# A change to a kernel

A Trainium2 kernel in raw Bass. Each change is traced through the code before it is run; then its result is given, and at the end why.

## The inputs

From the reference program:

~~~python
D_MODEL = 1024
BATCH = 1
SEQ = 512
DEPTH = 1
N_MEM = 256
CONV_CH = D_MODEL
CONV_WIDTH = 31
N_HEADS = 8
HEAD_DIM = D_MODEL // N_HEADS
ATTN_W = N_HEADS * HEAD_DIM
IDX_HEADS = 8
IDX_DIM = 64
TOPK_MAX = 256
Q_BLOCK = 128
X_HEADS = 4
X_HEAD_DIM = 128
X_W = X_HEADS * X_HEAD_DIM
D_FF = 4 * D_MODEL
EPS = 1e-6
IN_SIZES = (CONV_CH, CONV_CH, ATTN_W, ATTN_W, ATTN_W, IDX_HEADS * IDX_DIM, IDX_DIM, IDX_HEADS, D_MODEL, D_MODEL)
IN_WIDTH = sum(IN_SIZES)
ML_HEADS = 4
ML_QK = 64
ML_V = 128
ML_CONV = 4
ML_CHUNK = 64
MLA_HEADS = 8
MLA_NOPE = 64
MLA_ROPE = 32
MLA_V = 64
MLA_Q_RANK = 256
MLA_KV_RANK = 128
ROPE_THETA = 10000.0
D_FF_2 = 4 * D_MODEL
ML_WIDTH = ML_HEADS * ML_V
MLA_WIDTH = MLA_HEADS * MLA_V
MIX_WIDTH = ML_WIDTH + MLA_WIDTH
QK_COLS = 2 * ML_HEADS * ML_QK
GATE_COLS = 2 * ML_HEADS
IN_WIDTH_2 = QK_COLS + 2 * ML_WIDTH + GATE_COLS + MLA_Q_RANK + MLA_KV_RANK + MLA_ROPE
_drawn_inputs = setup_inputs
def setup_inputs(seed=0):
    out = dict(first_inputs(seed))
    for name, value in second_inputs(seed + 1).items():
        if name != "x":
            out[name + "_2"] = value
    return out
def setup_inputs(seed=0):
    import zlib
    import numpy as np
    out = dict(_drawn_inputs(seed))
    spreads = {}
    factors = {'norm_mix_g': 3.359,
     'b_gate': 8.0,
     'conv_ln_g': 5.128,
     'conv_ln_b': 5.342,
     'norm_x_g': 8.0,
     'norm_mem_g': 8.0,
     'conv_b_2': 15.195,
     'q_norm_2': 7.379,
     'kv_norm_2': 2.695,
     'norm_ffn_g': 4.187,
     'ml_head_norm_2': 7.511}
    for name, (base, spread) in spreads.items():
        noise = np.random.default_rng([zlib.crc32(name.encode()), seed]).standard_normal(out[name].shape)
        drawn = base * np.exp(spread * noise) if base else spread * noise
        out[name] = jnp.asarray(drawn.astype(out[name].dtype))
    for name, factor in factors.items():
        out[name] = (out[name] * factor).astype(out[name].dtype)
    return out
~~~

## The kernel

This version passes the check below. Parts that the changes do not touch are left out, as marked.

~~~python
from contextlib import ExitStack
import numpy as np
import concourse.bass as bass
from concourse import mybir
ALU = mybir.AluOpType
ACT = mybir.ActivationFunctionType
AX = mybir.AxisListType
F32 = mybir.dt.float32
F32R = mybir.dt.float32r
I32 = mybir.dt.int32
P = 128
D = 1024
# ... lines 13 to 33 left out
HALVES = 6
UPS = 4 * HALVES
BY_ORDER = ("L11", "S1", "S3", "S2", "L22", "L12", "S4")
SLOT = {name: n for n, name in enumerate(BY_ORDER)}
LEFT = ("L11", "L21", "L22", "L12")
SLOT["L21"] = SLOT["S1"]
M1, M5, M7, M6, M4, M2, M3 = range(7)
# ... lines 41 to 44 left out
def done_before(s, g):
    return (PARTS_DONE * HALVES + KB) * s + PARTS_DONE * g
def evac_before(s, g):
    return (PARTS_DONE * HALVES + WHOLE_STEPS + 1 + 2 * KB) * s + PARTS_DONE * g
def added_at(s, i):
    return evac_before(s, HALVES) + WHOLE_STEPS + 1 + (2 - s) * (i + 1)
def evens_first(s, g):
    return s == 1 and g < 2
def b_before(s, g):
    return (10 * HALVES + KB) * s + 10 * g
# ... lines 55 to 59 left out
def sum_at(s, j, n):
    g, p = j // 4, j // 2 % 2
    if evens_first(s, g):
        return 8 * (HALVES * s + g) + (p + n if n == 1 else 1 + 3 * p + n)
    return 8 * (HALVES * s + g) + 4 * p + n
# ... lines 65 to 135 left out
squares_added ssq_added ssqg_added start_hi start_ready start_scaled stat_ready stat_root tap_done
topk_step uq_out vm_rows wi_copied wi_turned x2_done x2_gained apart_hi apart_lo dn_sum dn_done dn_evac b_sum b_cast b_ready y_pool y_scaled y_written half_done half_rooted half_sums part_sq part_ssq qk_tanh post_tree post_sq first_w first_x
# ... lines 138 to 158 left out
def program(nc, stream, xT, memT, cols_in, consts_in, pos_in, out):
    with ExitStack() as ctx:
# ... lines 161 to 236 left out
        dn_raw = at("dn_raw", [P, 7, 1024], G0)
# ... lines 238 to 307 left out
        x_landed = [sem(f"x{i}_and_{name}_landed") for i, name in enumerate(LEFT)]
        dn_landed, LANDED_X, APART = x_landed, 16, 1
        x_again = sem("x_landed_again")
        out_landed = sem("out_landed")
        sems = {n: sem(n) for n in SEMAPHORES.split()}
        block = ctx.enter_context(nc.Block())
        def w_slot(t, slot, k, n=P):
            return t[:, slot, k * n:(k + 1) * n]
# ... lines 316 to 351 left out
        def _(sp):
# ... lines 353 to 366 left out
            def left(s, g, which):
                q = HALVES * s + g
                for name, last in zip(LEFT, (M1, M5, M4, M2)):
                    if name not in which:
                        continue
                    if g > 0:
                        sp.wait_ge(sems["dn_done"], done_before(s, g - 1) + 2 * (last + 1))
                    elif s == 0:
# ... lines 375 to 377 left out
                    sp.dma_start(dn_raw[:, SLOT[name], :], stream[CHUNKS + 4 * q + LEFT.index(name)]
                                 ).then_inc(dn_landed[LEFT.index(name)], 16)
# ... lines 380 to 387 left out
            left(0, 0, ("L11", "L21"))
            ring(CH["FF1"])
            left(0, 0, ("L22", "L12"))
            for c in range(CH["FF1"] + 1, CH["FF1"] + 4):
                ring(c)
            for g in range(HALVES):
                if g > 0:
                    left(0, g, LEFT)
                for j in range(4):
                    ring(CH["FF1"] + 4 * (g + 1) + j)
            for c in range(CH["FF1"] + UPS + 4, CH["FF2"] + 4):
                ring(c)
            left(1, 0, LEFT)
            for c in range(CH["FF2"] + 4, CH["FF2"] + 10):
                ring(c)
            left(1, 1, LEFT)
            for c in range(CH["FF2"] + 10, CH["FF2"] + 12):
                ring(c)
            for g in range(2, HALVES):
                left(1, g, LEFT)
                for j in range(4):
                    ring(CH["FF2"] + 4 * (g + 1) + j)
            for c in range(CH["FF2"] + UPS + 4, CHUNKS):
                ring(c)
            vector_adds = [j for j in range(KB) if j not in POOL_ADDS]
            for h in range(2):
                t = slice(h * HT, h * HT + HT)
                for i in range(KB):
                    if i in POOL_ADDS:
                        sp.wait_ge(sems["y_pool"], h * len(POOL_ADDS) + POOL_ADDS.index(i) + 1)
                    else:
                        sp.wait_ge(sems["y_written"], h * len(vector_adds) + vector_adds.index(i) + 1)
                    sp.dma_start(out[:, i, t], y_out[:, i, t]).then_inc(out_landed, 16)
            sp.wait_ge(out_landed, 16 * 2 * KB)
        @block.gpsimd
        def _(pool):
            nc.gpsimd.memset(conv_in[:, :, 0:PAD], 0.0).then_inc(sems["pad_zeroed"], 1)
            def remainder(c, j):
# ... lines 426 to 434 stand in the diff
                        pool.wait_ge(sems["dn_sum"], 4 * q + 3)
                    elif name == "L22":
                        pool.wait_ge(sems["dn_sum"], 4 * q + 2)
                    elif name in ("S2", "L12"):
                        pool.wait_ge(sems["dn_sum"], 4 * q + 4)
                    nc.gpsimd.tensor_tensor(dn_rest[:, n, :], dn_raw[:, n, :], dn_top[n].bitcast(F32), ALU.subtract
                                            ).then_inc(sems["apart_lo"], 1)
            last = CH["FF2"] // RING
            mix = CH["WO"] // RING
            spare = slice(NOPE + ROPE, P)
            def first_remainder(half, done):
                t = slice(half * T, half * T + T)
                nc.gpsimd.tensor_tensor(w_lo[:, 0, t], w_raw[:, 0, t], w_hi[:, 0, t].bitcast(F32), ALU.subtract
                                        ).then_inc(done, 1)
            pool.wait_ge(sems["apart_hi"], 1)
            first_remainder(0, sems["apart_lo"])
            pool.wait_ge(w_hi_done, 1)
            first_remainder(1, w_lo_done)
            pool.wait_ge(w_lo_done, RING)
            with pool.Fori(1, CH["FF1"] // RING) as i:
                for j in range(RING):
                    remainder(RING * i + j, j)
            for c in range(CH["FF1"] // RING * RING, CH["FF1"] + 4):
                remainder(c, c % RING)
            for g in range(HALVES):
                rest(0, g)
                for c in range(CH["FF1"] + 4 * (g + 1), CH["FF1"] + 4 * (g + 2)):
                    remainder(c, c % RING)
            for c in range(CH["FF1"] + UPS + 4, CH["CQ"] // RING * RING):
                remainder(c, c % RING)
            pool.wait_ge(sems["pv_done"], 4 * MLA_G)
            pool.wait_ge(w_lo_done, CH["CQ"] // RING * RING)
            nc.gpsimd.memset(qh[spare, :, :], 0.0).then_inc(sems["qk_rows_zeroed"], 1)
            pool.wait_ge(sems["qk_rows_zeroed"], 1)
# ... lines 469 to 488 left out
            def ml_lo(h):
# ... lines 490 to 492 left out
                nc.gpsimd.tensor_tensor(mix_lo[h], hml[:, h % 2, :], mix_hi[h].bitcast(F32), ALU.subtract
# ... lines 494 to 526 left out
            rest(1, 0, ("L11",))
# ... lines 528 to 532 left out
            for g in range(2, HALVES):
# ... lines 534 to 545 left out
        def _(pe):
# ... lines 547 to 552 left out
            def bank_free(o, first=None):
                if (o if first is None else first) >= DVE_FROM + RING:
                    pe.wait_ge(evac_dve, o - RING + 1 - DVE_FROM)
                elif first is not None or RING <= o <= DVE_FROM:
                    pe.wait_ge(evac_act, o - RING + 1)
            def chunk(c, slot, o, bank, hi, lo, width=T, ready=None, base=0, first=None, ks=range(KB)):
# ... lines 559 to 562 left out
                for k in ks:
                    if ready is not None:
                        pe.wait_ge(ready, base + k + 1)
                    m = three(ps[bank][:, 0:width], w_slot(w_hi, slot, k), w_slot(w_lo, slot, k),
# ... lines 567 to 569 left out
            def stage(name, n, hi, lo, width=T, ready=None, base=0):
                c0, o0 = CH[name], O[name]
                if n <= RING:
                    for j in range(n):
                        chunk(c0 + j, (c0 + j) % RING, o0 + j, (o0 + j) % RING, hi, lo, width,
                              ready if j == 0 else None, base)
                    return
                with pe.Fori(0, n // RING) as i:
                    for j in range(RING):
                        chunk(RING * i + c0 + j, (c0 + j) % RING, RING * i + (o0 + j), (o0 + j) % RING,
                              hi, lo, width, ready if j == 0 else None, base, first=o0 + j)
            def token_major(c0, o0, blocks, hi, lo, ready=None, base=0, beside=None, first=0):
                for t in range(first, RING):
                    slot = (c0 + t) % RING
                    for b in range(blocks):
# ... lines 585 to 590 left out
                        for kk in range(2):
                            k = 2 * t + kk
                            if ready is not None and b == 0:
                                pe.wait_ge(ready, base + k + 1)
                            o = ps[(o0 + b) % RING][:, :]
                            xh, xl = hi[:, k, b * P:(b + 1) * P], lo[:, k, b * P:(b + 1) * P]
                            wh, wl = w_slot(w_hi, slot, kk, T), w_slot(w_lo, slot, kk, T)
# ... lines 598 to 678 left out
                    pe.wait_ge(w_lo_done if kk else sems["apart_lo"], 1)
# ... lines 680 to 688 left out
            token_major(CH["V"], O["V"], TB, xu_hi, xu_lo, sems["start_ready"], 0, x_scales(0, (3, 2)), first=1)
            token_major(CH["V"] + 4, O["V"] + 4, TB, xu_hi, xu_lo, beside=x_scales(1, (0, 0)))
            stage("KI", 1, a_hi, a_lo, T, sems["start_ready"], KB)
            for j in range(4):
# ... lines 693 to 699 left out
                elif j == 2:
# ... lines 701 to 703 left out
            def mem_sums():
                pe.wait_ge(sems["mem_added"], 3)
                pe.wait_ge(sems["stat_root"], 1)
# ... lines 707 to 715 left out
            def mem_values(t, b):
# ... lines 717 to 730 left out
                elif b == MB - 1:
                    m.then_inc(chunk_done, 1)
            for n in range(3 * IDX_HEADS):
# ... lines 734 to 745 left out
                elif n % 3 < MB:
# ... lines 747 to 787 left out
            def x_hook(n):
                if n in X_FILLED:
                    quarter = 2 * 4 + X_FILLED.index(n)
# ... lines 791 to 794 left out
            def x_score(G, qb, o):
                h = G - X_G
                pe.wait_ge(evac_dve, O["QX"] + h + 1 - DVE_FROM)
                if h == 0 and qb < 2:
                    pe.wait_ge(sems["stat_root"], 3)
                return mm(o, qxT[:, h, qb * P:(qb + 1) * P], kxT[:, h, :])
            attend(X_G, XH, x_score, lambda G, kb: vx[:, kb, (G - X_G) * P:(G - X_G + 1) * P], x_hook)
            for j in range(XH):
                c = CH["OX"] + j
                pe.wait_ge(w_lo_done, c + 1)
                for r in range(2):
                    o = O["OX"] + 2 * j + r
                    bank_free(o)
                    for k in range(XH):
                        if j == 0 and r == 0:
                            pe.wait_ge(sems["o_ready"], X_G + k + 1)
                        m = three(ps[o % RING][:, :], w_slot(w_hi, c % RING, r * XH + k),
                                  w_slot(w_lo, c % RING, r * XH + k), xo_hi[:, k, :], xo_lo[:, k, :],
                                  k == 0, k == XH - 1)
                    if r == 0:
                        m.then_inc(sems["ox_first"], 1)
                m.then_inc(chunk_done, 1)
            def ff_up(s, j, ks=range(KB), ready=None, base=0):
                c, o = ff_chunk_at(s, j), ff_out_at(s, j)
                g = j // 4
                if g > 0 and ks[0] == 0 and up_bank(s, j) < RING:
                    pe.wait_ge(sems["dn_evac"], evac_before(s, min(g, HALVES) - 1) + 2 * (M4 + 1))
                chunk(c, c % RING, o if up_bank(s, j) < RING else None, up_bank(s, j), a_hi, a_lo, T, ready, base, ks=ks)
            def product(s, g, n, x, banks):
                q = HALVES * s + g
                pe.wait_ge(sems["apart_lo"], APART + PRODUCTS * q + n + 1)
                for h in range(2):
                    o = ps[banks[h]][:, :]
                    for p in range(2):
                        t = slice(h * P, h * P + P)
                        xh, xl = f7_hi[:, p, x, t], f7_lo[:, p, x, t]
                        wh, wl = dn_top[n][:, p * T:p * T + T], dn_rest[:, n, p * T:p * T + T]
                        mm(o, xh, wh, p == 0, False)
                        mm(o, xh, wl, False, False)
                        m = mm(o, xl, wh, False, p == 1)
                    m.then_inc(sems["dn_done"], 1)
# ... lines 836 to 842 stand in the diff
                product(s, g, M1, E1, (4, 5))
                if g > 0:
                    pe.wait_ge(sems["dn_evac"], evac)
                elif s == 1:
                    pe.wait_ge(evac_dve, ff_out_at(1, 6) - DVE_FROM)
                pe.wait_ge(sems["b_ready"], b_at(s, last, 2))
                product(s, g, M5, T1, (6, 7))
                pe.wait_ge(sems["b_ready"], b_at(s, last, 3))
                product(s, g, M7, T3, (0, 1))
                pe.wait_ge(sems["b_ready"], b_at(s, last, 4))
                product(s, g, M6, T2, (2, 3))
                pe.wait_ge(sems["dn_evac"], evac + 2 * (M7 + 1))
                product(s, g, M4, T4, (0, 1))
                pe.wait_ge(sems["dn_evac"], evac + 2 * (M1 + 1))
                pe.wait_ge(sems["b_ready"], b_at(s, last, 5))
                product(s, g, M2, O1, (4, 5))
                pe.wait_ge(sems["dn_evac"], evac + 2 * (M5 + 1))
                product(s, g, M3, O2, (6, 7))
            def turn_block(s, i):
                if i == 0:
                    pe.wait_ge(sems["dn_evac"], evac_before(s, HALVES) + WHOLE_STEPS)
                if i >= RING:
                    pe.wait_ge(sems["dn_evac"], added_at(s, i - RING))
                for tb in range(TB):
                    m = nc.tensor.transpose(ps[4 + i % RING][:, tb * P:(tb + 1) * P],
                                            ytok[:, tb, i * P:(i + 1) * P], ident)
                m.then_inc(sems["dn_done"], 1)
            def ff_last(s, downs):
                for j in range(KB):
                    ff_up(s, UPS + j)
                    if 2 <= j < 6:
                        turn_block(s, 2 * j - 4)
                        turn_block(s, 2 * j - 3)
                for j in range(UPS + KB, UPS + KB + downs):
                    c, o = ff_chunk_at(s, j), ff_out_at(s, j)
                    chunk(c, c % RING, o, o % RING, b_hi, b_lo, T, sems["b_ready"] if j == UPS + KB else None, b_before(s, HALVES))
# ... lines 879 to 886 left out
            for g in range(1, HALVES):
# ... lines 888 to 891 left out
            stage("CQ", 2, a_hi, a_lo, ready=sems["hg_ready"], base=2 * KB)
# ... lines 893 to 949 left out
            def values_step(tb, k):
# ... lines 951 to 963 left out
                elif k == KB - 1:
# ... lines 965 to 1074 left out
            def wo_step(j, i):
                c, o, k = CH["WO"] + j, O["WO"] + j, order[i]
                if i == 0:
# ... lines 1078 to 1080 left out
                    elif j == 1:
# ... lines 1082 to 1086 left out
                elif j == 0:
# ... lines 1088 to 1150 left out
                mm(ps[STAT][:, :], ones, mixed[:, 0, :]).then_inc(sems["post_summed"], 1)
# ... lines 1152 to 1175 left out
            for g in range(2, HALVES):
# ... lines 1177 to 1221 left out
        def _(act):
            A = nc.scalar
            rounded = [0]
            def round_chunk(c, slot, turn):
                act.wait_ge(raw_landed[slot], 16 * turn)
                if not isinstance(c, int) or c >= RING:
                    act.wait_ge(chunk_done, c - (RING - 1))
                A.copy(w_hi[:, slot, :], w_raw[:, slot, :]).then_inc(w_hi_done, 1)
# ... lines 1230 to 1234 left out
            def root(n, dst, bank, scale, width=T, sums=None):
# ... lines 1236 to 1239 left out
                A.activation(dst, ps[bank][:, 0:width], ACT.Sqrt, bias=eps, scale=scale).then_inc(sems["stat_root"], 1)
# ... lines 1241 to 1454 left out
            def top(s, g, *names):
                q = HALVES * s + g
                for name in names:
                    n = SLOT[name]
                    if name in LEFT:
                        act.wait_ge(dn_landed[LEFT.index(name)], LANDED_X + 16 * (q + 1))
                    else:
                        act.wait_ge(sems["dn_sum"], 4 * q + {"S3": 1, "S1": 2, "S2": 3, "S4": 4}[name])
                    if g > 0:
                        act.wait_ge(sems["dn_done"], done_before(s, g - 1) + 2 * (n + 1))
                    else:
                        act.wait_ge(chunk_done, CH[NAME[s]])
                    A.copy(dn_top[n], dn_raw[:, n, :]).then_inc(sems["apart_hi"], 1)
# ... lines 1468 to 1472 left out
            def even_casts(s, j):
                f, p = 32 * s + j, j // 2 % 2
                act.wait_ge(sems["f_sq"], f + 1)
                if j >= 4:
                    act.wait_ge(sems["dn_done"], done_before(s, j // 4))
# ... lines 1478 to 1489 left out
            def ff_half(s, g):
# ... lines 1491 to 1493 left out
                top(s, g, "S2", "L22")
                square_up(s, j + 1)
                odd_casts(s, j + 1)
                top(s, g, "L12", "S4")
# ... lines 1498 to 1502 left out
            def ff_last(s, last, beside=None, downs=KB):
                for j in range(UPS, UPS + KB + downs):
# ... lines 1505 to 1508 left out
                    if i < KB:
                        f = 32 * s + j
                        act.wait_ge(evac_dve, o + 1 - DVE_FROM)
                        if i >= 2:
                            act.wait_ge(sems["b_ready"], b_before(s, HALVES) + i - 1)
# ... lines 1514 to 1519 left out
            def rotary(j):
                if j == 0:
                    act.wait_ge(sems["dn_done"], done_before(0, HALVES))
# ... lines 1523 to 1528 left out
            top(0, 0, "L11", "S1", "S3")
            root(3, rstd[:, :], STAT, 1.0 / D)
            ff_half(0, 0)
            for g in range(1, HALVES):
                top(0, g, "L11", "S1", "S3")
# ... lines 1534 to 1541 left out
            A.activation(sq[:, 0, :], sq[:, 0, :], ACT.Sqrt, bias=eps).then_inc(sems["stat_root"], 1)
# ... lines 1543 to 1685 left out
            def wo_square(n):
# ... lines 1687 to 1690 left out
                elif n % WO_HALF == WO_HALF - 1:
# ... lines 1692 to 1735 left out
            top(1, 0, "L11")
# ... lines 1737 to 1744 left out
            root(9, rstd[:, :], STAT, 1.0 / D, sums=(sems["post_summed"], 1))
            top(1, 0, "S1", "S3")
            odd_casts(1, 1)
            top(1, 0, "S2")
            odd_casts(1, 3)
            top(1, 0, "L22", "L12", "S4")
# ... lines 1751 to 1753 left out
            top(1, 1, "L11")
            even_casts(1, 4)
            top(1, 1, "S1", "S3")
# ... lines 1757 to 1759 left out
            top(1, 1, "S2")
            square_up(1, 7)
            odd_casts(1, 7)
            top(1, 1, "L22", "L12", "S4")
            round_to(CH["FF2"] + 11 - AHEAD)
            for g in range(2, HALVES):
                top(1, g, "L11", "S1", "S3")
# ... lines 1767 to 1782 left out
        def _(dve):
# ... lines 1784 to 1786 left out
            def inverse(n, t):
                dve.wait_ge(sems["stat_root"], n + 1)
# ... lines 1789 to 1798 left out
            def out_lo(G):
                o, hi, lo = out_of(G)
                dve.wait_ge(sems["o_hi"], G + 1)
                V.tensor_tensor(lo, o, hi.bitcast(F32), ALU.subtract).then_inc(sems["o_ready"], 1)
# ... lines 1803 to 1833 left out
            def split_x(k):
                dve.wait_ge(sems["start_hi"], KB + k + 1)
                V.tensor_tensor(a_lo[:, k, :], x_raw[:, k, :], a_hi[:, k, :].bitcast(F32), ALU.subtract
# ... lines 1837 to 1847 left out
            def weights_lo(c):
# ... lines 1849 to 1851 left out
                V.tensor_tensor(w_lo[:, j, :], w_raw[:, j, :], w_hi[:, j, :].bitcast(F32), ALU.subtract
                                ).then_inc(w_lo_done, 1)
            for k in range(KB):
# ... lines 1855 to 1857 left out
                V.scalar_tensor_tensor(out=xu_lo[:, k, :], in0=x_raw[:, k, :], scalar=col("norm_mix_g", k),
                                       in1=xu_hi[:, k, :].bitcast(F32), op0=ALU.mult, op1=ALU.subtract
# ... lines 1860 to 1873 left out
            for k in range(KB):
                dve.wait_ge(sems["start_hi"], 2 * KB + k + 1)
                V.scalar_tensor_tensor(out=mem_lo[:, k, :], in0=mem_raw[:, k, :], scalar=col("norm_mem_g", k),
                                       in1=mem_hi[:, k, :].bitcast(F32), op0=ALU.mult, op1=ALU.subtract
                                       ).then_inc(sems["start_ready"], 1)
            low, high = slice(0, IDX_DIM), slice(IDX_DIM, 2 * IDX_DIM)
            def split_queries(j):
                dve.wait_ge(evac_act, O["QI"] + j + 1)
                bank = ps_of(O["QI"] + j)
                for n, (own, other) in enumerate(((low, high), (high, low))):
                    V.tensor_tensor(qi_parts[other, 2 * j + n, :], bank[own, :],
                                    qi_parts[own, 2 * j + n, :].bitcast(F32), ALU.subtract
# ... lines 1886 to 1890 left out
            for n, own in enumerate((low, high)):
                V.tensor_tensor(ki_lo[own, n, :], ps_of(O["KI"])[low, :], ki_hi[low, :].bitcast(F32), ALU.subtract
# ... lines 1893 to 1937 left out
            dve.wait_ge(sems["stat_root"], 2)
# ... lines 1939 to 2044 left out
            def split_conv(k):
                dve.wait_ge(sems["ln_hi"], k + 1)
                V.tensor_tensor(b_lo[:, k, :], conv_io[:, k, :], b_hi[:, k, :].bitcast(F32), ALU.subtract
# ... lines 2048 to 2058 left out
            for j in range(KB):
# ... lines 2060 to 2065 left out
                V.tensor_tensor(a_lo[:, j, :], gate_c[:, j, :], a_hi[:, j, :].bitcast(F32), ALU.subtract
# ... lines 2067 to 2072 left out
                if i == 0:
                    V.tensor_copy(ssq[:, :], sq[:, 0, :]).then_inc(sems["ssq_added"], 1)
                else:
                    dve.wait_ge(sems["ssq_added"], n)
                    V.tensor_tensor(ssq[:, :], ssq[:, :], sq[:, i % 2, :], ALU.add).then_inc(sems["ssq_added"], 1)
            def split_residual(hset, i, gain, hi, lo):
                dve.wait_ge(sems["hg_hi"], KB * (min(hset, 3)) + i + 1)
                V.scalar_tensor_tensor(out=lo[:, i, :], in0=res[:, i, :], scalar=gain,
                                       in1=hi[:, i, :].bitcast(F32), op0=ALU.mult, op1=ALU.subtract
                                       ).then_inc(sems["hg_ready"], 1)
            def accumulate(o, t, i, own=True):
                if own:
                    dve.wait_ge(evac_dve, o - DVE_FROM)
                V.tensor_tensor(t[:, i, :], ps_of(o), t[:, i, :], ALU.add).then_inc(evac_dve, 1)
            dve.wait_ge(x_again, 16)
            for j in range(KB):
                dve.wait_ge(chunk_done, CH["MX"] + j + 1)
                accumulate(O["MX"] + j, res, j, False)
                split_residual(0, j, col("norm_x_g", j), b_hi, b_lo)
                add_square(0, j)
            inverse(2, rstd[:, :])
            def x_queries(h):
                dve.wait_ge(chunk_done, CH["QX"] + h + 1)
                V.tensor_tensor(qxT[:, h, :], ps[(3, 0, 1, 3)[h]][:, :], rstd[:, :], ALU.mult).then_inc(evac_dve, 1)
            def x_hook(n):
                if n % 4 == 1 and n // 4 + 1 < XH:
                    x_queries(n // 4 + 1)
            x_queries(0)
            attend(X_G, XH, x_hook)
            for j in range(KB):
                if j % 2 == 0:
                    dve.wait_ge(sems["ox_first"], j // 2 + 1)
                else:
                    dve.wait_ge(chunk_done, CH["OX"] + j // 2 + 1)
# ... lines 2107 to 2141 stand in the diff
                if f >= 2:
                    dve.wait_ge(sems["f_sq"], f - 1)
                V.tensor_scalar(ff_t[:, j % 2, :], ps[up_bank(s, j)][:, :], 0.0, None, ALU.max).then_inc(evac_dve, 1)
            def even_block(s, j):
                f, p = 32 * s + j, j // 2 % 2
                block_f = ff_f[:, j % 4, :]
                dve.wait_ge(sems["f_sq"], f + 1)
                if j >= 4:
                    dve.wait_ge(sems["b_ready"], b_at(s, j - 4, 5))
                V.tensor_tensor(t1_of(p), block_f[:, HT:T], block_f[:, 0:HT], ALU.subtract
                                ).then_inc(sems["b_sum"], 1)
            def even_lo(s, j):
                p = j // 2 % 2
                dve.wait_ge(sems["b_cast"], b_at(s, j, 1))
                V.tensor_tensor(f7_lo[:, p, E1, :], ff_f[:, j % 4, 0:HT], f7_hi[:, p, E1, :].bitcast(F32), ALU.subtract
                                ).then_inc(sems["b_ready"], 1)
                dve.wait_ge(sems["b_cast"], b_at(s, j, 2))
                V.tensor_tensor(f7_lo[:, p, T1, :], t1_of(p), f7_hi[:, p, T1, :].bitcast(F32), ALU.subtract
                                ).then_inc(sems["b_ready"], 1)
            def odd_block(s, j):
                f, p = 32 * s + j, j // 2 % 2
                even_f, odd_f = ff_f[:, (j - 1) % 4, :], ff_f[:, j % 4, :]
                dve.wait_ge(sems["f_sq"], f + 1)
                if j >= 3:
                    dve.wait_ge(sems["b_ready"], b_at(s, j - 2, 5))
                V.tensor_tensor(comb[:, 1, :], odd_f[:, HT:T], even_f[:, HT:T], ALU.subtract).then_inc(sems["b_sum"], 1)
                V.tensor_tensor(comb[:, 2, :], odd_f[:, HT:T], t1_of(p), ALU.subtract).then_inc(sems["b_sum"], 1)
                dve.wait_ge(sems["b_sum"], sum_at(s, j, 3))
                V.tensor_tensor(comb[:, 3, :], odd_f[:, 0:HT], comb[:, 2, :], ALU.subtract).then_inc(sems["b_sum"], 1)
                dve.wait_ge(sems["b_cast"], b_at(s, j, 3))
                V.tensor_tensor(f7_lo[:, p, T3, :], comb[:, 1, :], f7_hi[:, p, T3, :].bitcast(F32), ALU.subtract
                                ).then_inc(sems["b_ready"], 1)
                dve.wait_ge(sems["b_cast"], b_at(s, j, 4))
                V.tensor_tensor(f7_lo[:, p, T2:T4 + 1, :], comb[:, 2:4, :], f7_hi[:, p, T2:T4 + 1, :].bitcast(F32),
                                ALU.subtract).then_inc(sems["b_ready"], 1)
                dve.wait_ge(sems["b_cast"], b_at(s, j, 5))
                V.tensor_tensor(f7_lo[:, p, O1:O2 + 1, :], odd_f.rearrange("p (h t) -> p h t", h=2),
                                f7_hi[:, p, O1:O2 + 1, :].bitcast(F32), ALU.subtract).then_inc(sems["b_ready"], 1)
            def take(s, g, n, dst, banks):
                for h in range(2):
                    dve.wait_ge(sems["dn_done"], done_before(s, g) + 2 * n + h + 1)
                    bank = ps[banks[h]][:, :]
                    if g == 0:
                        V.tensor_copy(dst[h], bank).then_inc(sems["dn_evac"], 1)
                    else:
                        dve.wait_ge(sems["dn_evac"], evac_before(s, g - 1) + 2 * n + h + 1)
                        V.tensor_tensor(dst[h], bank, dst[h], ALU.add).then_inc(sems["dn_evac"], 1)
            low, high = slice(0, T), slice(T, D)
            y11 = [ytok[:, h, low] for h in range(2)]
            y12 = [ytok[:, 2 + h, low] for h in range(2)]
            y21 = [ytok[:, h, high] for h in range(2)]
            y22 = [ytok[:, 2 + h, high] for h in range(2)]
            a1_part, a5_part, u2_part = ([x[:, h, :] for h in range(2)] for x in (a1, a5, u2))
            def take_products(s, g):
                take(s, g, M1, a1_part, (4, 5))
                take(s, g, M5, a5_part, (6, 7))
                take(s, g, M7, y22, (0, 1))
                take(s, g, M6, u2_part, (2, 3))
                take(s, g, M4, y21, (0, 1))
                take(s, g, M2, y11, (4, 5))
                take(s, g, M3, y12, (6, 7))
            def ff_half(s, g):
                j = 4 * g
# ... lines 2205 to 2211 stand in the diff
                even_block(s, j + 2)
                even_lo(s, j + 2)
                evict_up(s, j + 3)
                odd_block(s, j + 3)
                take_products(s, g)
            def ff_whole(s):
                top, end = slice(0, 2), slice(2, 4)
                def whole(n, dst, src):
                    dve.wait_ge(sems["dn_evac"], evac_before(s, HALVES) + n)
                    V.tensor_tensor(dst, dst, src, ALU.add).then_inc(sems["dn_evac"], 1)
                whole(0, u2[:, :, :], a1[:, :, :])
                whole(0, ytok[:, top, low], a1[:, :, :])
                whole(1, a5[:, :, :], u2[:, :, :])
                whole(3, ytok[:, end, low], a5[:, :, :])
                whole(3, u2[:, :, :], ytok[:, end, high])
                whole(5, ytok[:, top, high], u2[:, :, :])
                whole(5, ytok[:, end, high], a5[:, :, :])
                V.tensor_tensor(r2[:, :], rstd[:, :], rstd[:, :], ALU.mult).then_inc(sems["dn_evac"], 1)
            def add_turned(s, i):
                bank = ps[4 + i % RING][:, :]
                dve.wait_ge(sems["dn_done"], done_before(s, HALVES) + i + 1)
                if i == 0:
                    dve.wait_ge(sems["dn_evac"], evac_before(s, HALVES) + WHOLE_STEPS + 1)
                if s == 1:
                    V.tensor_tensor(ffy[:, i, :], bank, r2[:, :], ALU.mult).then_inc(sems["dn_evac"], 1)
                    return
                if i > 0:
                    dve.wait_ge(sems["dn_evac"], added_at(0, i - 1))
                V.tensor_tensor(y_part[:, :], bank, r2[:, :], ALU.mult).then_inc(sems["dn_evac"], 1)
                dve.wait_ge(sems["dn_evac"], added_at(0, i) - 1)
                V.tensor_tensor(res[:, i, :], res[:, i, :], y_part[:, :], ALU.add).then_inc(sems["dn_evac"], 1)
            def ff_last(s, dst, last, beside=None, downs=KB):
                for j in range(UPS, UPS + KB + downs):
                    o, i = ff_out_at(s, j), j - UPS
# ... lines 2246 to 2249 left out
                    if i < KB:
# ... lines 2251 to 2256 left out
                        dve.wait_ge(sems["b_cast"], b_before(s, HALVES) + i + 1)
                        V.tensor_tensor(b_lo[:, i, :], ff_f[:, i % 2, :], b_hi[:, i, :].bitcast(F32), ALU.subtract
# ... lines 2259 to 2267 left out
            def last_ff1(i):
                split_residual(2, i, g2g[:, i:i + 1], a_hi, a_lo)
                add_square(2, i)
                dve.wait_ge(sems["res_sqg"], i + 1)
                if i == 0:
                    V.tensor_copy(ssq_g[:, :], sq_g[:, :]).then_inc(sems["ssqg_added"], 1)
                else:
                    dve.wait_ge(sems["ssqg_added"], i)
                    V.tensor_tensor(ssq_g[:, :], ssq_g[:, :], sq_g[:, :], ALU.add).then_inc(sems["ssqg_added"], 1)
            rr = slice(NOPE, NOPE + ROPE)
            ang, kq = angle[:, 0, :], angle[:, 1, :]
            cosT, sinT = ropet[:, 0, :], ropet[:, 1, :]
            def stepwise(ins, n):
                ins.then_inc(sems["rope_step"], 1)
                dve.wait_ge(sems["rope_step"], n)
            def rotary(j):
                if j == 4:
                    dve.wait_ge(sems["late_landed"], 16)
                    stepwise(V.tensor_copy(ang, posi[:, :]), 1)
                    stepwise(V.tensor_scalar(ang, ang, con("misc", 1, INV_COL), None, ALU.mult), 2)
                if 4 < j < 7:
                    dst, turn_off, off = ((sinT, 0.0, 0.0), (cosT, 0.25, float(np.pi / 2)))[j - 5]
                    n = 2 + 6 * (j - 5)
                    stepwise(V.tensor_scalar(kq, ang, 1.0 / TWO_PI, turn_off, ALU.mult, ALU.add), n + 1)
                    stepwise(V.tensor_scalar(kq, kq, ROUND, ROUND, ALU.add, ALU.subtract), n + 2)
                    src = ang
                    for i, part in enumerate((PI_HI, PI_MID, PI_LO)):
                        stepwise(V.scalar_tensor_tensor(out=dst, in0=kq, scalar=-part, in1=src, op0=ALU.mult,
                                                        op1=ALU.add), n + 3 + i)
                        src = dst
                    stepwise(V.tensor_scalar(dst, dst, off, PI_SAFE, ALU.add, ALU.min), n + 6)
                    V.tensor_scalar(dst, dst, -PI_SAFE, None, ALU.max).then_inc(sems["angles"], 1)
                if j == 2 * KB - 1:
                    dve.wait_ge(sems["sines"], 2)
# ... lines 2302 to 2316 stand in the diff
            rt = ssq
            inverse(4, rstd[:, :])
            V.tensor_tensor(sq[:, 0, :], rstd[:, :], rstd[:, :], ALU.mult).then_inc(sems["rt_step"], 1)
            dve.wait_ge(sems["rt_step"], 1)
            dve.wait_ge(sems["stat_ready"], 6)
            V.scalar_tensor_tensor(out=sq[:, 0, :], in0=ps[5][:, :], scalar=1.0 / D, in1=sq[:, 0, :],
                                   op0=ALU.mult, op1=ALU.mult).then_inc(sems["rt_step"], 1)
            inverse(5, sq[:, 0, :])
            V.tensor_tensor(rt[:, :], sq[:, 0, :], rstd[:, :], ALU.mult).then_inc(sems["rt_step"], 1)
            dve.wait_ge(sems["rt_step"], 3)
            for i in range(2):
                dve.wait_ge(chunk_done, CH["CQ"] + i + 1)
                V.tensor_tensor(cq[:, i, :], ps_of(O["CQ"] + i), rt[:, :], ALU.mult).then_inc(evac_dve, 1)
            dve.wait_ge(chunk_done, CH["CKV"] + 1)
            V.tensor_tensor(cq[:, 2, :], ps_of(O["CKV"]), rt[:, :], ALU.mult).then_inc(evac_dve, 1)
            dve.wait_ge(chunk_done, CH["KR"] + 1)
            V.tensor_tensor(krT[:, :], ps_of(O["KR"]), rt[:, :], ALU.mult).then_inc(evac_dve, 1)
            dve.wait_ge(sems["rt_turned"], 1)
            V.tensor_copy(rtcol[:, :], ps[6][:, 0:T:P]).then_inc(sems["rt_step"], 1)
            V.memset(qk_in[:, :, 0:ML_TAPS - 1], 0.0).then_inc(sems["rt_step"], 1)
            dve.wait_ge(sems["rt_step"], 5)
            def qk_out(j):
                dve.wait_ge(chunk_done, CH["QK"] + j + 1)
                V.tensor_tensor(qk_in[:, j, ML_TAPS - 1:], ps_of(O["QK"] + j), rt[:, :], ALU.mult
                                ).then_inc(evac_dve, 1)
            def qk_tap(pair, k):
                for e, j in enumerate((pair, pair + 2)):
                    if k == 0:
                        dve.wait_ge(evac_dve, O["QK"] + j + 1 - DVE_FROM)
                    x, w = qk_in[:, j, k:k + T], col("conv_w_2", j * ML_TAPS + k)
                    if k == 0:
                        V.tensor_scalar(qk_ml[:, j, :], x, w, col("conv_b_2", j), ALU.mult, ALU.add
                                        ).then_inc(sems["ml_conv"], 1)
                    else:
                        dve.wait_ge(sems["ml_conv"], 2 * ML_TAPS * pair + 2 * (k - 1) + e + 1)
# ... lines 2352 to 2360 left out
            for i in range(3):
                dve.wait_ge(sems["cn_hi_done"], i + 1)
                V.tensor_tensor(cn_lo[:, i, :], cq[:, i, :], cn_hi[:, i, :].bitcast(F32), ALU.subtract
# ... lines 2364 to 2367 left out
            def chained(ins):
                ins.then_inc(sems["row_step"], 1)
# ... lines 2370 to 2381 left out
            chained(V.tensor_tensor(gt[g4, 1, :], gt[g4, 1, :], gt[g4, 2, :], ALU.subtract))
# ... lines 2383 to 2525 left out
            def pair_lo(p):
                dve.wait_ge(sems["o_hi"], MLA_G + p + 1)
                V.tensor_tensor(mix_lo[ML_HEADS + p], ps[2][:, :], mix_hi[ML_HEADS + p].bitcast(F32), ALU.subtract
# ... lines 2529 to 2531 left out
            chained(V.tensor_tensor(gt[g4, 0, :], gt[g4, 0, :], gt[g4, 3, :], ALU.subtract))
# ... lines 2533 to 2593 left out
            def post_split(h, j):
                t = slice(h * HT, h * HT + HT)
                dve.wait_ge(sems["hg_hi"], KB * (3 + h) + j + 1)
                V.scalar_tensor_tensor(out=a_lo[:, j, t], in0=res[:, j, t], scalar=col("norm_pre_mlp_2", j),
                                       in1=a_hi[:, j, t].bitcast(F32), op0=ALU.mult, op1=ALU.subtract
# ... lines 2599 to 2613 left out
            post_scale(0, 0)
            post_scale(0, 1)
            post_scale(0, 2)
            post_split(0, 0)
            post_scale(0, 3)
            weights_lo(CH["FF2"] + 1)
            post_split(0, 1)
            wo_out(4)
            post_scale(0, 4)
            post_split(0, 2)
            wo_out(5)
            post_scale(0, 5)
            post_split(0, 3)
            wo_add(4)
            post_scale(0, 6)
            post_split(0, 4)
            post_scale(0, 7)
            post_split(0, 5)
            weights_lo(CH["FF2"] + 2)
            post_split(0, 6)
            post_split(0, 7)
            half_spread(1, 2)
            post_scale(1, 0)
            post_scale(1, 1)
            for j in range(2, KB):
                post_scale(1, j)
                post_split(1, j - 2)
            post_split(1, KB - 2)
            post_split(1, KB - 1)
            post_tree(0)
            post_tree(1)
            evict_up(1, 0)
            evict_up(1, 1)
            even_block(1, 0)
# ... lines 2648 to 2684 stand in the diff
                _, a, b = PARTS[n]
                if n in LAST_PART:
                    return
                dve.wait_ge(sems["part_sq"], len(WO_PARTS) + n + 1)
                if n == 0:
                    V.tensor_copy(ssq[:, :], sq[:, 0, :]).then_inc(sems["part_ssq"], 1)
                else:
                    dve.wait_ge(sems["part_ssq"], WO_ADDED + added(n - 1))
                    V.tensor_tensor(ssq[:, a:b], ssq[:, a:b], sq[:, n % 2, a:b], ALU.add
                                    ).then_inc(sems["part_ssq"], 1)
            def end_out(n):
                j, a, b = PARTS[n]
                o = O["FF2"] + UPS + KB + n
                if n < KB:
                    dve.wait_ge(sems["half_done"], WO_HALF + n - WHOLE + 1)
                else:
                    dve.wait_ge(chunk_done, CHUNKS - KB + j + 1)
                dve.wait_ge(evac_dve, o - DVE_FROM)
                V.tensor_tensor(ffy[:, j, a:b], ps[o % RING][:, a:b], ffy[:, j, a:b], ALU.add).then_inc(evac_dve, 1)
            def scale_end(h, k):
                t = slice(h * HT, h * HT + HT)
                if k == 0:
                    dve.wait_ge(sems["scales_ready"], 4 + h)
                V.scalar_tensor_tensor(out=ffy[:, k, t], in0=ffy[:, k, t], scalar=col("norm_post_mlp_2", k),
                                       in1=ps[(5, 7)[h]][:, t], op0=ALU.mult, op1=ALU.mult
                                       ).then_inc(sems["y_scaled"], 1)
            def add_last(h, k):
                t = slice(h * HT, h * HT + HT)
                if k not in POOL_ADDS:
                    dve.wait_ge(sems["y_scaled"], h * KB + k + 1)
                    V.tensor_tensor(y_out[:, k, t], ffy[:, k, t], res[:, k, t], ALU.add).then_inc(sems["y_written"], 1)
            ff_last(1, ffy, add_part, downs=WHOLE)
            for n in range(WHOLE, KB):
                end_out(n)
# ... lines 2719 to 2747 left out
def _stream(i):
# ... lines 2749 to 2782 left out
    def feed_forward(up, down):
        for g in range(HALVES):
# ... lines 2785 to 2825 left out
def _packed(i):
    c = np.zeros((P, NCOLS), np.float32)
    for name, n in COLS:
        if name == "conv_w":
            c[:, COL[name]:COL[name] + n] = i[name][0].reshape(TAPS, KB, P).transpose(2, 1, 0).reshape(P, n)
        elif name == "conv_w_2":
            c[:, COL[name]:COL[name] + n] = i[name][0].reshape(ML_TAPS, 4, P).transpose(2, 1, 0).reshape(P, n)
        elif name == "b_gates_2":
# ... lines 2834 to 2874 left out
~~~

## The check

Each version is built for the chip and then run in the instruction-level simulator with its race detector on. The run must end, and the outputs must be finite and agree with the reference within bounds. A version can fail by a data race, a semaphore race, a deadlock, NaN or inf, wrong values, a read of memory that it has not written, or a refusal by the build. The simulator fills memory that was never written with NaN and refuses most reads of bytes that still belong to an earlier tile.

## Change 1, to the kernel above

~~~diff
--- before.py
+++ after.py
@@ -426,9 +426,44 @@
                 pool.wait_ge(w_hi_done, c + 1)
                 nc.gpsimd.tensor_tensor(w_lo[:, j, :], w_raw[:, j, :], w_hi[:, j, :].bitcast(F32),
                                         ALU.subtract).then_inc(w_lo_done, 1)
+            def left_sum(s, g, name):
+                q = HALVES * s + g
+                base = done_before(s, g - 1)
+                def slot(name):
+                    return dn_raw[:, SLOT[name], :]
+                def landed(name):
+                    pool.wait_ge(dn_landed[LEFT.index(name)], LANDED_X + 16 * (q + 1))
+                if name == "S3":
+                    landed("L11")
+                    landed("L21")
+                    if g > 0:
+                        pool.wait_ge(sems["dn_done"], base + 2 * (M7 + 1))
+                    ins = nc.gpsimd.tensor_tensor(slot("S3"), slot("L11"), slot("L21"), ALU.subtract)
+                elif name == "S1":
+                    landed("L22")
+                    pool.wait_ge(sems["dn_sum"], 4 * q + 1)
+                    ins = nc.gpsimd.tensor_tensor(slot("S1"), slot("L21"), slot("L22"), ALU.add)
+                elif name == "S2":
+                    if g > 0:
+                        pool.wait_ge(sems["dn_done"], base + 2 * (M6 + 1))
+                    pool.wait_ge(sems["dn_sum"], 4 * q + 2)
+                    ins = nc.gpsimd.tensor_tensor(slot("S2"), slot("S1"), slot("L11"), ALU.subtract)
+                else:
+                    landed("L12")
+                    if g > 0:
+                        pool.wait_ge(sems["dn_done"], base + 2 * (M3 + 1))
+                    pool.wait_ge(sems["dn_sum"], 4 * q + 3)
+                    ins = nc.gpsimd.tensor_tensor(slot("S4"), slot("L12"), slot("S2"), ALU.subtract)
+                ins.then_inc(sems["dn_sum"], 1)
             def rest(s, g, names=BY_ORDER):
                 q = HALVES * s + g
                 for name in names:
+                    if name == "L11":
+                        left_sum(s, g, "S3")
+                        left_sum(s, g, "S1")
+                        left_sum(s, g, "S2")
+                    elif name == "S2":
+                        left_sum(s, g, "S4")
                     n = SLOT[name]
                     pool.wait_ge(sems["apart_hi"], APART + PRODUCTS * q + n + 1)
                     if name in ("L11", "S1"):
@@ -836,7 +871,7 @@
             def ff_down(s, g):
                 last, evac = 4 * g + 2, evac_before(s, g)
                 if g == 0:
-                    pe.wait_ge(sems["stat_root"], (4, 7)[s])
+                    pe.wait_ge(sems["stat_root"], (4, 9)[s])
                 else:
                     pe.wait_ge(sems["dn_evac"], evac_before(s, g - 1) + 2 * (M2 + 1))
                 pe.wait_ge(sems["b_ready"], b_at(s, last, 1))
@@ -2107,35 +2142,6 @@
                 accumulate(O["OX"] + j, res, j)
                 split_residual(1, j, col("norm_ffn_g", j), a_hi, a_lo)
                 add_square(1, j)
-            def left_sum(s, g, name):
-                q = HALVES * s + g
-                base = done_before(s, g - 1)
-                def slot(name):
-                    return dn_raw[:, SLOT[name], :]
-                def landed(name):
-                    dve.wait_ge(dn_landed[LEFT.index(name)], LANDED_X + 16 * (q + 1))
-                if name == "S3":
-                    landed("L11")
-                    landed("L21")
-                    if g > 0:
-                        dve.wait_ge(sems["dn_done"], base + 2 * (M7 + 1))
-                    ins = V.tensor_tensor(slot("S3"), slot("L11"), slot("L21"), ALU.subtract)
-                elif name == "S1":
-                    landed("L22")
-                    dve.wait_ge(sems["dn_sum"], 4 * q + 1)
-                    ins = V.tensor_tensor(slot("S1"), slot("L21"), slot("L22"), ALU.add)
-                elif name == "S2":
-                    if g > 0:
-                        dve.wait_ge(sems["dn_done"], base + 2 * (M6 + 1))
-                    dve.wait_ge(sems["dn_sum"], 4 * q + 2)
-                    ins = V.tensor_tensor(slot("S2"), slot("S1"), slot("L11"), ALU.subtract)
-                else:
-                    landed("L12")
-                    if g > 0:
-                        dve.wait_ge(sems["dn_done"], base + 2 * (M3 + 1))
-                    dve.wait_ge(sems["dn_sum"], 4 * q + 3)
-                    ins = V.tensor_tensor(slot("S4"), slot("L12"), slot("S2"), ALU.subtract)
-                ins.then_inc(sems["dn_sum"], 1)
             def evict_up(s, j):
                 f = 32 * s + j
                 dve.wait_ge(chunk_done, ff_chunk_at(s, j) + 1)
@@ -2205,7 +2211,6 @@
                 evict_up(s, j)
                 even_block(s, j)
                 even_lo(s, j)
-                left_sum(s, g, "S4")
                 evict_up(s, j + 1)
                 odd_block(s, j + 1)
                 evict_up(s, j + 2)
@@ -2302,15 +2307,9 @@
                     V.tensor_scalar(sinT, sinT, con("misc", 1, SIGN_COL), None, ALU.mult
                                     ).then_inc(sems["rope_step"], 1)
             dve.wait_ge(sems["gains_ready"], 2)
-            left_sum(0, 0, "S3")
-            left_sum(0, 0, "S1")
-            left_sum(0, 0, "S2")
             ff_half(0, 0)
             inverse(3, rstd[:, :])
             for g in range(1, HALVES):
-                left_sum(0, g, "S3")
-                left_sum(0, g, "S1")
-                left_sum(0, g, "S2")
                 ff_half(0, g)
             ff_whole(0)
             ff_last(0, res, last_ff1, rotary)
@@ -2648,37 +2647,26 @@
             even_lo(1, 0)
             evict_up(1, 2)
             evict_up(1, 3)
-            left_sum(1, 0, "S3")
-            left_sum(1, 0, "S1")
             even_block(1, 2)
             even_lo(1, 2)
             odd_block(1, 1)
-            left_sum(1, 0, "S2")
             odd_block(1, 3)
-            left_sum(1, 0, "S4")
             evict_up(1, 4)
             evict_up(1, 5)
             dve.wait_ge(sems["stat_root"], 9)
             V.reciprocal(rstd[:, :], rstd[:, :]).then_inc(sems["rstd_ready"], 1)
             take_products(1, 0)
             dve.wait_ge(sems["rstd_ready"], 11)
-            left_sum(1, 1, "S3")
-            left_sum(1, 1, "S1")
             even_block(1, 4)
             even_lo(1, 4)
             evict_up(1, 6)
             even_block(1, 6)
             even_lo(1, 6)
             odd_block(1, 5)
-            left_sum(1, 1, "S2")
             evict_up(1, 7)
             odd_block(1, 7)
-            left_sum(1, 1, "S4")
             take_products(1, 1)
             for g in range(2, HALVES):
-                left_sum(1, g, "S3")
-                left_sum(1, g, "S1")
-                left_sum(1, g, "S2")
                 ff_half(1, g)
             ff_whole(1)
             def add_part(n):
~~~

### Trace

1. Hunks in order.
- Pool block: `left_sum` is defined on `nc.gpsimd`. It touches `dn_raw` slots 0 to 6 and waits on `dn_landed`, `dn_done` and `dn_sum`. `rest` calls S3, S1, S2 before name "L11" and S4 before name "S2".
- `ff_down`: the `stat_root` wait for s=1 goes from 7 to 9.
- DVE block: `left_sum` is removed, along with its calls in `ff_half`, before the g loops of s=0 and s=1, and in the hand-ordered s=1, g=0 and g=1 code.

2. Numbers. `BY_ORDER` gives slots L11=0, S1=1, S3=2, S2=3, L22=4, L12=5, S4=6, and L21 shares slot 1. M1, M5, M7, M6, M4, M2, M3 are 0 to 6, so product n uses slot n.

3. Operand legality. All operands are fp32 SBUF slices of `dn_raw`, [128, 1024]. The Trainium skill's PSUM page bars GpSimd from PSUM only, and `dn_raw` is not PSUM: DMA writes it, and DMA cannot reach PSUM. S1 writes exactly over its first input. Legal.

4. Does each (s, g) still give four `dn_sum` increments? In `rest(0, g)` the order is S3, S1, S2, L11, S1, S3, then S4, S2, L22, L12, S4. For q=0, `dn_sum` runs 1, 2, 3, 4; for q=3 it starts at 12 and ends at 16; for q=11 it ends at 48. For (1,0) the printed call is `rest(1, 0, ("L11",))`, which makes three. The remainder of that group lies in left-out lines, but the `apart_lo` targets `APART + PRODUCTS * q + n + 1` need each name once per q, so "S2" comes once and gives the fourth. The DVE increments are all gone, so one engine raises the semaphore.

5. Read-after-write on Pool. The GPSIMD page of the Trainium skill warns that consecutive Pool instructions are no barrier between cores. S1 waits `4 * q + 1` before overwriting L21, which S3 read. S2 waits `4 * q + 2` before reading S1. S4 waits `4 * q + 3` before reading S2. The remainders of L11 and S1 wait 4q+3, and that of S2 waits 4q+4. The S3 remainder waits `apart_hi` for slot 2, and ACT raised that only after `dn_sum` 4q+1. Each is a completion wait.

6. Write-after-read from the previous g. S3 writes slot 2 after `dn_done` base+6, the end of product M7. That product waited for `apart_lo` of n=2, after Pool's read, itself after ACT's copy through `apart_hi`. S2 uses base+8 for slot 3 and S4 uses base+14 for slot 6. For g=1, s=0, base is `done_before(0, 0)` = 0, giving 6, 8 and 14: the right products.

7. At g=0, s=1 no `dn_done` wait is made. Could S3 for q=6 overwrite slot 2 while q=5 is read? Pool's own q=5 remainder waited for the ACT copy, which settles ACT. Pool's read was complete before PE could finish q=5's products, and Pool later waits for `w_lo_done` of remainders that it issued after that read. Closed for `dn_raw` itself.

8. DMA refill. The next L11 load waits for M1's `dn_done`, and M1 waits for L11's remainder, after `dn_sum` 4q+3. So S3 and S2 have read slot 0. L22 is refilled after M4, whose remainder follows S1. L12 is refilled after M2, whose remainder follows `dn_sum` 4q+4. Each refill is ordered after its new Pool reader.

9. Can Pool stall for ever? Before, the L11 remainder waited for `dn_sum` 4q+3, hence for the DVE S3, S1 and S2 with the same `landed` and `dn_done` waits, plus all DVE work in front of them. The S2 remainder waited for 4q+4 in the same way. The new sums stand directly before those remainders, so Pool's position needs nothing that it did not already need. ACT's S1 and S3 copies wait for 4q+2 and 4q+1, which Pool reaches before it asks for any of that q's `apart_hi`. Thus no cycle ACT to Pool to ACT. SP issues all four left loads of a g together (for q=0, `ring(CH["FF1"])` lies between pairs, and its slot depends on remainders before `rest(0, 0)`). Closed.

10. What did product M1 of (1,0) lose? Formerly its L11 remainder waited for DVE S2, after `odd_block(1, 1)`. That block waited for `b_cast` from ACT `odd_casts(1, 1)`, issued after `root(9, ...)`. So the old chain kept M1, writing banks 4 and 5, behind that root's read of the STAT bank. The new chain for L11 needs only `top(1, 0, "L11")`, issued before the root. The changed wait `(4, 9)[s]` restores this order if 9 counts that root. DVE's `dve.wait_ge(sems["stat_root"], 9)` immediately before `V.reciprocal(rstd[:, :], ...)` takes 9 as the count at which `rstd` is written, although root's argument is also 9; that argument is not shown to be the count. The old chain already made M1 wait for this root, so value 9 adds no cycle.

11. Other banks of (1,0). M1 still waits `b_ready` at `b_at(1, 2, 1)`, raised by `even_lo(1, 2)`, which DVE issues after `evict_up(1, 3)`. M5 waits `evac_dve` through up output 5. M7 waits for `b_at(..., 3)`. These waits remain. For g>0, M1's `b_ready` wait follows `take_products(s, g - 1)` on DVE, whose queue the Trainium skill's PSUM page calls strict FIFO.

12. The DVE code left behind. Do neighbours depend on the removed operations? `odd_block(1, 3)` waits `b_ready` at `b_at(1, 1, 5)` before rewriting `comb`. `even_block(1, 4)` waits `b_at(1, 0, 5)`. `comb[:, 3, :]` follows `sum_at`. The `rstd_ready` 11 wait remains. No removed wait guarded those buffers.

13. First use of the aliased space. `dn_raw` sits at `G0`. At (0,0) Pool has passed `remainder(FF1 + 3)`, which follows `w_hi_done` FF1+4; by `round_chunk` that copy waited for `chunk_done` FF1+3-(RING-1), which is FF1 with RING=4. So the OX products are over. At (1,0) S3 and S2 may write slots 2 and 3 once L11, L21 and L22 land, earlier than DVE did. The waits for s=0 in `left`, any for s=1, and the other tenants of `G0`, are left out. Likewise the L11 remainder may write `dn_rest` earlier, after `apart_hi`, whose copy waited for `chunk_done` CH["FF2"]. No printed line shows another tenant live there, so no fault can be stated.

14. Weighing. Counts, refills, in-group hazards and the wait graph close. The riskiest access is the early Pool write of S3 at (1,0), ordered by `landed("L11")` and `landed("L21")` and otherwise resting on unprinted reuse of `G0`. The one visible lost order, the STAT bank, is replaced by the value 9. The forecast is a pass, with a data race at (1,0) as the main alternative.

Verdict before the run: it passes the check (chance of passing: 75 in 100).

### Result

The version passed the check. It also gave the right result on a Trainium2 chip.

## Why change 1 passed

A near version failed with a data race:

~~~text
PsumBankConflict: PSUM bank conflict (core 0): PE WRITE(bank4) and the earlier Activation READ(bank4) both use PSUM bank 4, partitions 0-31, and nothing orders them: the earlier instruction is Activation instruction #883 and engine PE is only synchronized with Activation instructions through #881.
Prior Instruction I-11212 : ACT Activation wait:S[post_summed]>=1 out=[dt.float32@rstd_66_set:[[512, 128], [1, 512]]] in=[dt.float32@bank4_set:[[512, 128], [1, 512]], dt.float32@consts_75_set+896:[[904, 128], [1, 1]], 0.0009765625, 0] func=ActivationFunctionType.Sqrt  update:S[stat_root]++1
[cut]
~~~

From that version to this one:

~~~diff
--- before.py
+++ after.py
@@ -872,5 +872,5 @@
                 last, evac = 4 * g + 2, evac_before(s, g)
                 if g == 0:
-                    pe.wait_ge(sems["stat_root"], (4, 7)[s])
+                    pe.wait_ge(sems["stat_root"], (4, 9)[s])
                 else:
                     pe.wait_ge(sems["dn_evac"], evac_before(s, g - 1) + 2 * (M2 + 1))
~~~

Moving `left_sum` to Pool could most easily have broken PSUM bank 4 at (1,0). `root(9, rstd[:, :], STAT, ...)` reads that bank on ACT, and product M1 writes `(4, 5)`.

Before the change, M1's L11 remainder waited for `dn_sum` 4q+3. DVE issued that S2 after `odd_block(1, 1)`, which needed ACT's `odd_casts(1, 1)`, issued after the root. This carried the order without a direct wait. With Pool making S3, S1 and S2, L11's remainder needs only the landings, earlier sums and `top(1, 0, "L11")`, which precedes the root.

`pe.wait_ge(sems["stat_root"], (4, 9)[s])` now supplies the order directly. The near version has 7 there. Its message shows the ACT Sqrt reading bank 4 into `rstd`, waiting on `post_summed`, as #883, with PE synchronized only through #881. The PE instruction is cut, but is likely M1 of (1,0).

The deciding rule, from the message and the PSUM page, is that two engines on one bank and quadrant need an order. The Pool sums also keep completion waits on `dn_sum` between dependent instructions.

The trace in hindsight. The forecast was right. Step 10 decided it: it found the order lost through the DVE sums and its replacement by the wait for 9. Step 1 misplaces some removed calls: they stood inside the g loops of s=0 and s=1, and before `ff_half(0, 0)`, not before both loops. Step 7's conclusion for `dn_raw` rests on Pool's own waits: its remainder of q=5 had waited for ACT's copy, and its later wait for `w_lo_done` covers that remainder. Step 10 left open whether 9 counts that root, since `root` is partly left out; the pair of runs settles that waiting for 9 removes the conflict that 7 allowed. Step 13 rested on the unprinted tenants of `G0`, and step 4 on the left-out rest of (1,0). The pass shows no race or deadlock from them in that run.

To carry over. When work moves from one engine's queue to another, list the orders that its old place carried through semaphores to third engines, PSUM bank reuse included. Check that each lost one has a wait, direct or through a chain of other engines' waits, whose count covers the other access.
